# A change to a kernel

A Trainium2 kernel in Tile. Each change is traced through the code before it is run; then its result is given, and at the end why.

## The inputs

From the reference program:

~~~python
D_MODEL = 1024
BATCH = 1
SEQ = 256
DEPTH = 1
HEAD_DIM = 64
N_HEADS_MOBA = 8
N_HEADS_SB = 8
D_MOBA = N_HEADS_MOBA * HEAD_DIM
D_SB = N_HEADS_SB * HEAD_DIM
MOBA_BLOCK = 256
MOBA_TOP_K = 3
Q_CHUNK = 128
ROPE_THETA = 500000.0
ROPE_DIM = HEAD_DIM // 4
D_FF = 2816
FFN_RES = 0.5
EPS = 1e-6
D_IN = 3 * D_MOBA + 3 * D_SB + 2 * D_MODEL
NEG = -1e30
kernel_name = "hybrid_moba_stickbreaking_macaron"
_drawn_inputs = setup_inputs
def setup_inputs(seed: int = 0) -> dict:
    key = jax.random.key(seed)
    ks = jax.random.split(key, 18)
    def w(k, shape, fan_in):
        return jax.random.normal(k, shape, jnp.float32) * fan_in ** -0.5
    def gain(k):
        return 1.0 + 0.05 * jax.random.normal(k, (DEPTH, D_MODEL), jnp.float32)
    return {
        "x": jax.random.normal(ks[0], (BATCH, SEQ, D_MODEL), jnp.float32),
        "positions": jnp.broadcast_to(jnp.arange(SEQ, dtype=jnp.int32), (BATCH, SEQ)),
        "ffn1_norm": gain(ks[1]),
        "ffn1_w_gate": w(ks[2], (DEPTH, D_MODEL, D_FF), D_MODEL),
        "ffn1_w_up": w(ks[3], (DEPTH, D_MODEL, D_FF), D_MODEL),
        "ffn1_w_down": w(ks[4], (DEPTH, D_FF, D_MODEL), D_FF),
        "mix_norm": gain(ks[5]),
        "w_in": w(ks[6], (DEPTH, D_MODEL, D_IN), D_MODEL),
        "b_gate": 0.02 * jax.random.normal(ks[7], (DEPTH, 2 * D_MODEL), jnp.float32),
        "w_branch_moba": w(ks[8], (DEPTH, D_MOBA, D_MODEL), D_MOBA),
        "w_branch_sb": w(ks[9], (DEPTH, D_SB, D_MODEL), D_SB),
        "w_out": w(ks[10], (DEPTH, D_MODEL, D_MODEL), D_MODEL),
        "ffn2_norm": gain(ks[11]),
        "ffn2_w_gate": w(ks[12], (DEPTH, D_MODEL, D_FF), D_MODEL),
        "ffn2_w_up": w(ks[13], (DEPTH, D_MODEL, D_FF), D_MODEL),
        "ffn2_w_down": w(ks[14], (DEPTH, D_FF, D_MODEL), D_FF),
        "final_norm": 1.0 + 0.05 * jax.random.normal(ks[15], (D_MODEL,), jnp.float32),
    }
def setup_inputs(seed=0):
    import zlib
    import numpy as np
    out = dict(_drawn_inputs(seed))
    spreads = {}
    factors = {'b_gate': 8.0, 'ffn2_norm': 3.029}
    for name, (base, spread) in spreads.items():
        noise = np.random.default_rng([zlib.crc32(name.encode()), seed]).standard_normal(out[name].shape)
        drawn = base * np.exp(spread * noise) if base else spread * noise
        out[name] = __import__('jax').numpy.asarray(drawn.astype(out[name].dtype))
    for name, factor in factors.items():
        out[name] = (out[name] * factor).astype(out[name].dtype)
    return out
~~~

## The kernel

This version passes the check below. Parts that the changes do not touch are left out, as marked.

~~~python
from contextlib import ExitStack
import concourse.bass as bass
import concourse.tile as tile
from concourse import mybir
from concourse.masks import make_identity
from concourse._compat import with_exitstack
F32 = mybir.dt.float32
F32R = mybir.dt.float32r
BF16 = mybir.dt.bfloat16
I32 = mybir.dt.int32
AF = mybir.ActivationFunctionType
ALU = mybir.AluOpType
AX = mybir.AxisListType
PSUM = bass.MemoryType.PSUM
P = 128
T = 256
D = 1024
FF = 2816
KD = D // P
FB = FF // 256
KF = FF // P
HD = 64
NH = 8
EPS = 1e-6
NEG = -1e30
CH = 2
N_TILES = 376
SEVENS = (0, 2, 4, 6), (0, 2, 4, 6)
W_IN = FB * KD + 2 * KF + 3 * len(SEVENS[0])
W_BR = W_IN + 10 * KD
W_OUT = W_BR + 16
W_FFN2 = W_OUT + 2 * KD
TAILS = {1: 7, 2: 4}
WB = 10
HALVES = slice(0, 256), slice(256, 512)
D_SUMS = 2
D_POST = 3
D_TURNED = 3
D_MOVE = 2
D_MOVED = 12
D_LANDED = 6
D_PIECE = 2
D_TURN = 10
D_READY = 7
D_NORM = 4
D_SQUARES = 3
D_EIGHT = 6
D_BOTH = 8
D_PAIR = (6, 1)
D_MERGE = 8
D_GIVEN = ((1, 4), (7, 10))
D_RMS0 = 16
D_RMS1 = 4
AHEAD0 = 4
N_WARM = 6
D_LANE = 11
D_APART = 6
D_MOBA = (7, 5, 7)
D_STICK = (7, 6, 6, 6)
AHEAD = 7
AHEAD_DOWN = 9
INV_FREQ = [
    float.fromhex(s)
    for s in (
        "0x1.0p+0", "0x1.8d275ep-3", "0x1.34119p-5", "0x1.ddee9cp-8",
        "0x1.72ba44p-10", "0x1.1f91fp-12", "0x1.be2188p-15", "0x1.5a0f4ep-17",
    )
]
def _inv_two_pi_pieces(n):
    from fractions import Fraction
    rest = 1 / Fraction(
        "6.283185307179586476925286766559005768394338798750211641949889184615632812572417997256"
    )
    out = []
    for _ in range(n):
        e = 0
        while rest * Fraction(2) ** e < 2048:
            e += 1
        piece = Fraction(int(rest * Fraction(2) ** e)) / Fraction(2) ** e
        out.append(float(piece))
        rest -= piece
    return out
TURNS = _inv_two_pi_pieces(5)
TWO_PI = 6.2831850
class Weave:
    def __init__(self):
        self.now = 0
        self.tasks = []
    def add(self, gen, delay=0, long=False):
        self.tasks.append([self.now + delay, gen, long])
    def begin(self, gen):
        self.add(gen, next(gen))
    def _step(self, task):
        try:
            d = next(task[1])
        except StopIteration:
            self.tasks.remove(task)
            return True
        task[0] = self.now + max(d, 1)
        return d > 0
    def tick(self):
        self.now += 1
        for task in sorted(self.tasks, key=lambda task: task[2]):
            if task[0] <= self.now and self._step(task) and task[2]:
                return
    def flush(self, long=False):
        while any(long or not task[2] for task in self.tasks):
            self.now += 1
            for task in list(self.tasks):
                if long or not task[2]:
                    self._step(task)
def _items():
    out, n = [], 0
    def plain(count):
        nonlocal n
        out.extend((n + i, None) for i in range(count))
        n += count
    for f in range(2):
        plain(FB * KD)
        for g in range(KF // 2):
            if g in SEVENS[f]:
                out.extend((n, j) for j in range(7))
                n += 4
            else:
                plain(4)
        if f == 0:
            plain(W_FFN2 - W_IN)
    assert n == N_TILES
    return out
class Weights:
    def __init__(self, nc, pool, early, sums, stream, gain, bufs, ahead):
        self.early, self.sums, self.items = early, sums, _items()
        self.nc, self.pool, self.stream, self.gain = nc, pool, stream, gain
        self.bufs, self.ahead = bufs, ahead
        self.loaded = self.ready = self.freed = self.at = 0
        self.raw, self.parts, self.behind = {}, {}, {}
    def load(self, n, tiles=0):
        n = min(n, N_TILES // CH)
        while self.loaded < n * CH + tiles:
            c, j = divmod(self.loaded, CH)
            if j == 0:
                nm = f"raw{c}"
                self.raw[c] = self.early(nm) if c < 12 else self.pool.tile([P, CH * 512], F32, name=nm, tag="raw", bufs=4)
            step = 1 if c < 3 else CH
            s = slice(j * 512, (j + step) * 512)
            for piece in HALVES if self.loaded == 0 else (s,):
                self.nc.sync.dma_start(self.raw[c][:, piece], self.stream[c, :, piece])
            self.loaded += step
    def tile(self, s):
        return self.raw[s // CH][:, s % CH * 512:s % CH * 512 + 512]
    def seventh(self, s, j):
        if j < 4:
            if j == 0:
                self.made = {}
            a, b, o = ((1, 0, 3), (3, 1, 4), (3, 3, 5), (2, 5, 6))[j]
            self.made[o] = self.sums(f"T{s}_{o}")
            b = self.made[b] if j > 1 else self.tile(s + b)
            self.nc.vector.tensor_sub(self.made[o], self.tile(s + a), b)
        raw = self.made[j] if j > 2 else self.tile(s + (0, 2, 3)[j])
        return raw, {1: s // CH, 3: s // CH + 1}.get(j)
    def split(self):
        i = self.ready
        s, j = self.items[i]
        used = s // CH if s % CH == CH - 1 else None
        if j is None:
            self.load(s // CH + 1)
            raw = self.tile(s)
        else:
            self.load(s // CH + (2 if j else 1))
            raw, used = self.seventh(s, j)
        hi = self.pool.tile([P, 512], F32R, name=f"wh{i}", tag="wh", bufs=self.bufs)
        lo = self.pool.tile([P, 512], F32R, name=f"wl{i}", tag="wl", bufs=self.bufs)
        g = self.gain(i)
        if g is None:
            self.nc.scalar.copy(hi, raw)
            self.nc.vector.tensor_sub(lo, raw, hi.bitcast(F32))
        else:
            for s in HALVES if i == 0 else (slice(0, 512),):
                self.nc.scalar.activation(hi[:, s], raw[:, s], AF.Copy, scale=g)
                self.nc.vector.scalar_tensor_tensor(lo[:, s], raw[:, s], g, hi[:, s].bitcast(F32),
                                                    op0=ALU.mult, op1=ALU.subtract)
        self.parts[i] = hi, lo
        self.ready += 1
        if i in self.behind:
            self.behind.pop(i)()
        if used is not None:
            del self.raw[used]
            self.load(used + 1 + 4)
    def pump(self):
        if self.ready < min(self.freed + self.bufs, self.at + self.ahead, len(self.items)):
            self.split()
    def get(self, i):
        self.at = max(self.at, i)
        while self.ready <= i:
            assert self.ready < self.freed + self.bufs
            self.split()
        return self.parts[i]
    def done(self, i):
        assert i == self.freed
        self.freed += 1
        del self.parts[i]
@with_exitstack
def hybrid_layer_kernel(ctx, tc, x, xt, pos, g_final, bgate, wstream, out):
    nc = tc.nc
    ctx.enter_context(tc.manual_schedule(engines={mybir.EngineType.PE, mybir.EngineType.SP}))
    ordered = ExitStack()
    ordered.enter_context(tc.manual_schedule())
    consts = ctx.enter_context(tc.tile_pool(name="consts", bufs=1))
    wpool = ctx.enter_context(tc.tile_pool(name="wpool", bufs=1))
    work = ctx.enter_context(tc.tile_pool(name="work", bufs=1))
    psum = ctx.enter_context(tc.tile_pool(name="psum", bufs=1, space=PSUM))
    def acc_bank(nm):
        return psum.tile([P, 512], F32, name=nm, tag="acc", bufs=3)
    def y_bank(nm):
        return psum.tile([P, 512], F32, name=nm, tag="y", bufs=1)
    def two_banks(nm):
        return psum.tile([P, 1024], F32, name=nm, tag="pr", bufs=2)
    def big(nm, dt=F32R):
        return work.tile([P, 1024], dt, name=nm, tag="big", bufs=23)
    def wide(nm, w=768):
        return work.tile([P, w], F32, name=nm, tag="f", bufs=4)
    def wide_r(nm):
        return work.tile([P, 768], F32R, name=nm, tag="r", bufs=4)
    def row512(nm):
        return work.tile([P, 512], F32, name=nm, tag="tok", bufs=4)
    h = [consts.tile([P, D], F32, name=f"h{t}") for t in range(2)]
    first = consts.tile([P, 3 * KD + T], F32, name="first")
    gk = first[:, 0:3 * KD]
    posi = consts.tile([P, 2], I32, name="posi")
    def gain(i):
        for n, (lo, hi) in enumerate(((0, FB * KD), (W_IN, W_BR), (W_FFN2, W_FFN2 + FB * KD))):
            if lo <= i < hi:
                k = (i - lo) % KD
                if n == 0 and i < 2 * KD:
                    k = i // 2
                if n == 2 and i - lo < 3 * KD:
                    k = (i - lo) // 12 * 4 + (i - lo) % 4
                return gk[:, n * KD + k:n * KD + k + 1]
        return None
    W = Weights(nc, wpool, lambda nm: big(nm, F32), row512, wstream, gain, WB, AHEAD0)
    xin = [big(f"xin{j}", F32) for j in range(2)]
    def load_x(queue, k0, k1):
        s = slice(k0 % 4 * T, k0 % 4 * T + (k1 - k0) * T)
        queue.dma_start(xin[k0 // 4][:, s], xt[:, 3 * KD + k0 * T:3 * KD + k1 * T])
    nc.scalar.dma_start(first, xt[:, 0:3 * KD + T])
    W.load(0, 1)
    nc.scalar.preload_act_table_set("silu_and_others")
    W.load(1)
    load_x(nc.sync, 1, 2)
    W.load(2)
    load_x(nc.sync, 2, 3)
    W.load(3)
    load_x(nc.sync, 3, 4)
    W.load(4)
    load_x(nc.sync, 4, 6)
    W.load(6)
    load_x(nc.sync, 6, 8)
    nc.sync.dma_start(h[0], x[0:P, :])
    W.load(7)
    nc.sync.dma_start(h[1], x[P:T, :])
    W.load(8)
    nc.sync.dma_start(posi, pos)
    zeros = consts.tile([P, P], BF16, name="zeros")
    nc.vector.memset(zeros, 0.0)
    ident = consts.tile([P, P], F32, name="ident")
    make_identity(nc, ident)
    mask_a = consts.tile([P, 2, 2 * P], F32, name="mask_a")
    nc.gpsimd.memset(mask_a, 0.0)
    mask4 = mask_a.rearrange("p j (i s) -> p (j i) s", i=2)
    nc.gpsimd.affine_select(out=mask4, in_=mask4, compare_op=ALU.is_ge, fill=NEG,
                            base=0, pattern=[[0, 4], [-1, P]], channel_multiplier=1)
    ones_f = wide("ones_f", 256)
    nc.gpsimd.memset(ones_f, -1.0)
    nc.gpsimd.affine_select(out=ones_f[:, 0:P], in_=ones_f[:, 0:P], compare_op=ALU.is_ge, fill=0.0,
                            base=0, pattern=[[-1, P]], channel_multiplier=1)
    sums = consts.tile([P, 2 * P], F32R, name="sums")
    nc.gpsimd.tensor_copy(sums, ones_f)
    tri, ones = sums[:, 0:P], sums[:, P:2 * P]
    warm = y_bank("warm")
    def keep_warm(banks, stop=True):
        for bank in banks:
            nc.tensor.matmul(bank.rearrange("p (a b) -> p a b", b=P), zeros, zeros.unsqueeze(1).to_broadcast([P, 4, P]),
                             start=True, stop=stop)
    weave = Weave()
    marks = {}
    def mm3(o, ah, al, w, first, last):
        wh, wl = w
        nc.tensor.matmul(o, ah, wh, start=first, stop=False)
        nc.tensor.matmul(o, ah, wl, start=False, stop=False)
        nc.tensor.matmul(o, al, wh, start=False, stop=last)
    def unit(o, a, w, first, last):
        mm3(o, a[0], a[1], w, first, last)
        weave.tick()
        W.pump()
    def unit_pair(os, blocks, w, first, last):
        wh, wl = w
        for o, (ah, al) in zip(os, blocks):
            nc.tensor.matmul(o, ah, wh, start=first, stop=False)
            nc.tensor.matmul(o, al, wh, start=False, stop=False)
        for o, (ah, al) in zip(os, blocks):
            nc.tensor.matmul(o, ah, wl, start=False, stop=last)
            weave.tick()
            W.pump()
    def unit_halves(os, blocks, w):
        for n, q in ((0, 0), (1, 0), (0, 1)):
            for s in HALVES:
                for o, a in zip(os, blocks):
                    nc.tensor.matmul(o[:, s], a[n], w[q][:, s], start=False, stop=False)
        for _ in os:
            weave.tick()
            W.pump()
    def split(dst_h, dst_l, src, hi_engine=None, rest=nc.vector):
        (hi_engine or nc.scalar.copy)(dst_h, src)
        rest.tensor_sub(dst_l, src, dst_h.bitcast(F32))
    def square(t, ms, cols):
        junk = work.tile([P, D], BF16, name=f"sq_{ms.name}", tag="junk", bufs=1)
        nc.scalar.activation(junk[:, cols], h[t][:, cols], AF.Square, scale=1.0 / 32.0, accum_out=ms)
    def inv_rms(t, nm, r):
        v = consts.tile([P, 4], F32, name=f"v_{nm}{t}")
        m, half, e = v[:, 0:1], v[:, 1:2], v[:, 2:3]
        square(t, m, slice(0, D))
        yield 2
        nc.vector.tensor_scalar(m, m, EPS, None, op0=ALU.add)
        nc.vector.tensor_scalar(r.bitcast(I32), m.bitcast(I32), -0.5, 1597463007.0, op0=ALU.mult, op1=ALU.add)
        nc.gpsimd.tensor_scalar(half, m, -0.5, None, op0=ALU.mult)
        for _ in range(3):
            newton(nc.gpsimd, r, half, e)
    def newton(g, r, half, e):
        g.tensor_scalar(e, r, r, half, op0=ALU.mult, op1=ALU.mult)
        g.tensor_scalar(r, e, 1.5, r, op0=ALU.add, op1=ALU.mult)
    class Normed:
        def __init__(self, t, nm):
            self.t, self.nm = t, nm
            self.parts = big(f"{nm}h{t}"), big(f"{nm}l{t}")
            self.r = consts.tile([P, 1], F32, name=f"r_{nm}{t}")
            self.there = set()
        def half(self, c, src=None):
            s = slice(c * 512, c * 512 + 512)
            src = h[self.t][:, s] if src is None else src
            tp = two_banks(f"tp_{self.nm}{self.t}{c}")[:, 0:512]
            for k in range(4):
                nc.tensor.transpose(tp[:, k * P:(k + 1) * P], src[:, k * P:(k + 1) * P], ident)
            split(self.parts[0][:, s], self.parts[1][:, s], tp)
            self.there.add(c)
        def moved(self, c):
            s = slice(c * 512, c * 512 + 512)
            q = big(f"{self.nm}q{self.t}{c}", F32)
            nc.vector.transpose(slots(q[:, 0:512], 4), plain(h[self.t][:, s]))
            yield D_SQUARES
            queues = [nc.sync, nc.gpsimd]
            if self.t == 0:
                queues = [nc.gpsimd, nc.sync, nc.gpsimd] if self.nm == "u" else [nc.gpsimd] + queues * 2
            yield from exchange(q[:, 512:1024], q[:, 0:512], 4, queues, 1)
            yield D_EIGHT
            split(plain(self.parts[0][:, s]), plain(self.parts[1][:, s]), slots(q[:, 512:1024], 4))
            self.there.add(c)
        @staticmethod
        def moved_both(c, norms):
            s = slice(c * 512, c * 512 + 512)
            squares, moved = [big(f"{norms[0].nm}{i}{c}", F32) for i in "sm"]
            for t in range(2):
                nc.vector.transpose(slots(squares, 8)[:, t:t + 7:2], plain(h[t][:, s]))
                yield None if t == 0 else D_SQUARES
            yield from exchange(moved, squares, 8, [nc.sync, nc.gpsimd], 1)
            yield D_BOTH
            for t in range(2):
                split(plain(norms[t].parts[0][:, s]), plain(norms[t].parts[1][:, s]), slots(moved, 8)[:, t:t + 7:2])
                norms[t].there.add(c)
                yield 1
        def rms(self):
            weave.begin(inv_rms(self.t, self.nm, self.r))
        def blk(self, k):
            assert k // 4 in self.there
            return [q[:, k * P:(k + 1) * P] for q in self.parts]
    class Given(Normed):
        made = [big(f"x{q}{j}") for j in range(2) for q in "hl"]
        def __init__(self, t):
            self.t, self.nm = t, "x"
            self.r = consts.tile([P, 1], F32, name=f"r_x{t}")
        @classmethod
        def split(cls, k0, k1):
            s = slice(k0 % 4 * T, k0 % 4 * T + (k1 - k0) * T)
            j = k0 // 4
            src = first[:, 3 * KD:] if k0 == 0 else xin[j][:, s]
            split(cls.made[2 * j][:, s], cls.made[2 * j + 1][:, s], src, nc.vector.tensor_copy if k0 == 0 else None)
        def blk(self, k):
            o = k % 4 * T + self.t * P
            return [q[:, o:o + P] for q in self.made[k // 4 * 2:k // 4 * 2 + 2]]
    def later(f, *args):
        f(*args)
        return
        yield
    def lagged(n, lag):
        for k in range(n + lag):
            if k < n:
                yield 0, k
            if k >= lag:
                yield 1, k - lag
    def slots(q, n):
        return q[:, 0:n * P].rearrange("p (g s w) -> p s g w", g=4, s=n)
    def plain(q):
        return q.rearrange("p (s g w) -> p s g w", g=4, w=32)
    def exchange(moved, squares, n, queues, gap):
        w = 32
        for m in range(16):
            i, j = divmod(m, 4)
            queues[m % len(queues)].dma_start(moved[j * w:j * w + w, i * n * w:(i + 1) * n * w],
                                              squares[i * w:i * w + w, j * n * w:(j + 1) * n * w])
            if m % len(queues) == len(queues) - 1:
                yield gap
    def three_blocks(x, base, banks, evac):
        for c in range(2):
            for t, n in lagged(12, 2 if c else KD - 2):
                b, k = divmod(n, 4)
                i = base + c * 12 + n
                unit(banks(t, b), x[t].blk(c * 4 + k), W.get(i), c == 0 and k == 0, c == 1 and k == 3)
                if t == 1:
                    W.done(i)
                if c == 1 and k == 3:
                    evac(b, t, banks(t, b))
    def ffn(base, xn, nm, on_half, lag, last=False):
        hts, crossed = {}, {}
        squares = {}
        sevens = SEVENS[1 if last else 0]
        def hidden(b, t, bank):
            sh = wide(f"sh_{nm}{b}_{t}", 512)
            silu = nc.scalar.activation(sh[:, 0:256], bank[:, 0:256], AF.Silu, scale=xn[t].r)
            prod = nc.vector.scalar_tensor_tensor(sh[:, 256:512], bank[:, 256:512], xn[t].r, sh[:, 0:256],
                                                  op0=ALU.mult, op1=ALU.mult)
            marks["silu"], marks["prod"] = silu.ins, prod.ins
            p = b // 2
            n = min(8, 4 * (FB - 2 * p))
            if p not in squares:
                squares[p] = big(f"hs_{nm}{b}", F32)
            dst = slots(squares[p], n)[:, b % 2 * 4 + t:b % 2 * 4 + t + 3:2]
            nc.vector.transpose(dst, plain(sh[:, 256:512]))
            if t == 1 and (b % 2 or b == FB - 1):
                weave.add(turn_hidden(p, n), D_TURNED)
        def turn_hidden(p, n):
            moved = big(f"hm_{nm}{p}", F32)
            yield from exchange(moved, squares[p], n, [nc.gpsimd if p > 3 else nc.sync], D_MOVE)
            yield D_MOVED
            hts[p] = big(f"hth_{nm}{p}"), big(f"htl_{nm}{p}")
            split(plain(hts[p][0][:, 0:n * P]), plain(hts[p][1][:, 0:n * P]), slots(moved, n))
            for g in range(2 * p, 2 * p + 2):
                if g in sevens:
                    a11, a21, a12, a22 = (slots(moved, n)[:, g % 2 * 4 + s] for s in range(4))
                    yield D_SUMS
                    raw = wide(f"cs_{nm}{g}", 512)
                    s1, s3, s2, s4 = (plain(raw)[:, s] for s in range(4))
                    nc.vector.tensor_add(s1, a21, a22)
                    nc.vector.tensor_sub(s3, a11, a21)
                    nc.vector.tensor_sub(s2, s1, a11)
                    nc.vector.tensor_sub(s4, a12, s2)
                    yield D_SUMS
                    both = big(f"c_{nm}{g}")
                    split(both[:, 0:512], both[:, 512:1024], raw)
                    crossed[g] = [[both[:, q * 512 + m * P:q * 512 + (m + 1) * P] for q in range(2)] for m in range(4)]
        for b in range(FB):
            if b == 1:
                W.ahead = AHEAD
            if b == 3 and last:
                ordered.enter_context(tc.manual_schedule())
            banks = {}
            if b == 0 and lag == 0:
                pairs = [two_banks(f"gu_{nm}{c}") for c in range(2)]
                os = [[pair[:, t * 512:t * 512 + 512] for t in range(2)] for pair in pairs]
                for i in range(2 * KD):
                    k, c = divmod(i, 2)
                    blocks = [xn[t].blk(k) for t in range(2)]
                    if i == 0:
                        keep_warm(os[c], False)
                        unit_halves(os[c], blocks, W.get(base))
                    else:
                        unit_pair(os[c], blocks, W.get(base + i), k == 0, k == KD - 1)
                    W.done(base + i)
                for c in range(2):
                    for t in range(2):
                        weave.add(later(hidden, c, t, os[c][t]), D_GIVEN[c][t])
            if b == 0 and lag:
                gus = {}
                def gu_bank(t, b):
                    if (t, b) not in gus:
                        if b < 2:
                            pair = two_banks(f"gu_{nm}{b}")
                            gus[0, b], gus[1, b] = pair[:, 0:512], pair[:, 512:1024]
                        else:
                            gus[t, b] = acc_bank(f"gu_{nm}{b}_{t}")
                    return gus[t, b]
                three_blocks(xn, base, gu_bank, lambda b, t, ps: weave.add(later(hidden, b, t, ps), D_PAIR[t] if b < 2 else 0))
            for t, k in lagged(KD, 2) if b > (2 if lag else 1) else ():
                if k == 0:
# ... lines 493 to 497 left out
                if k == KD - 1:
                    weave.add(later(hidden, b, t, banks[t]))
        base += FB * KD
        banks = {}
        def out_bank(t, c):
            if (t, c) not in banks:
                if (t, c) != (1, 1):
                    banks[t, c] = acc_bank(f"dn_{nm}{t}{c}")
                else:
                    banks[t, c] = y_bank(f"dn_{nm}{t}{c}")
            return banks[t, c]
        def down(t, c, k, i, piece=None):
            o = k % 4 * 256 + t * P
            ht = [q[:, o:o + P] for q in hts[k // 4]]
            w = W.get(i)
            if piece is not None:
                if k == head:
                    banks[piece] = two_banks(f"dn_{nm}p{piece}")
                cols = slice(piece * 256, piece * 256 + 256)
                mm3(banks[piece][:, 0:256], *ht, [q[:, cols] for q in w], k == head, k == KF - 1)
                weave.tick()
                W.pump()
            else:
                first = (t, c) not in started
                started.add((t, c))
                unit(out_bank(t, c), ht, w, first, k == (behind if last and (t, c) == (1, 1) else KF - 1))
        def residual(t, c, piece=None):
            if piece is None:
                ps, s = banks[t, c][:, 0:512], slice(c * 512, c * 512 + 512)
            else:
                ps = banks[piece][:, 0:256]
                s = slice(c * 512 + piece * 256, c * 512 + piece * 256 + 256)
            nc.vector.scalar_tensor_tensor(h[t][:, s], ps, 0.5, h[t][:, s], op0=ALU.mult, op1=ALU.add)
        common, started = {}, set()
        def seven(g, i):
            def blk(k, t):
                o = k % 4 * 256 + t * P
                return [q[:, o:o + P] for q in hts[k // 4]]
            if not common:
                for pair in ("XY", "ZV"):
                    both = two_banks(f"dn_{nm}{pair}")
                    common.update(zip(pair, (both[:, 0:512], both[:, 512:1024])))
            s1, s3, s2, s4 = crossed[g]
            for o, a in (("X", blk(2 * g, 0)), ((0, 0), blk(2 * g + 1, 0)), ((0, 1), s4),
                         ("V", s1), ("Z", s3), ("Y", s2), ((1, 0), blk(2 * g + 1, 1))):
                shared, first = o in common, o not in started
                started.add(o)
                unit(common[o] if shared else out_bank(*o), a, W.get(i), first, shared and g == sevens[-1])
                W.done(i)
                i += 1
        def post():
            def add(t, c, src):
                s = slice(c * 512, c * 512 + 512)
                nc.vector.scalar_tensor_tensor(h[t][:, s], src, 0.5, h[t][:, s], op0=ALU.mult, op1=ALU.add)
            xs, w, r, wv = (row512(f"{q}_{nm}") for q in ("xs", "xy", "xyz", "xyv"))
            add(0, 0, common["X"])
            nc.scalar.copy(xs, common["X"])
            yield 1
            nc.vector.tensor_add(w, common["Y"], xs)
            yield 1
            nc.vector.tensor_add(r, common["Z"], w)
            yield 1
            add(1, 0, r)
            yield 1
            nc.vector.tensor_add(wv, common["V"], w)
            yield 1
            add(0, 1, wv)
            yield 1
            rv = row512(f"xyzv_{nm}")
            nc.vector.tensor_add(rv, common["V"], r)
            yield 1
            add(1, 1, rv)
        tail = TAILS[2 if last else 1]
        head = KF - tail
        behind = max(k for k in range(head) if k // 2 not in sevens)
        i = base
        W.ahead = AHEAD_DOWN
        for k in range(head):
            if k // 2 in sevens:
                if k % 2:
                    seven(k // 2, i)
                    i += 7
                    if k // 2 == sevens[-1]:
                        weave.add(post(), D_POST)
                continue
            for c in range(2):
# ... lines 584 to 587 left out
        weave.flush()
        if not last:
            ordered.close()
        base = i
        W.ahead = AHEAD
        if last:
            residual(1, 1)
        for t, c in ((0, 0), (0, 1), (1, 0), (1, 1)) if last else ((0, 0), (1, 0), (0, 1), (1, 1)):
            pieces = (0, 1) if last and (t, c) == (1, 1) else (None,)
            for piece in pieces:
                for k in range(head, KF):
                    i = base + c * tail + k - head
                    down(t, c, k, i, piece)
                    if t == 1 and piece in (None, 1):
                        W.done(i)
                residual(t, c, piece)
# ... lines 604 to 607 left out
    for i, k0, k1 in ((1, 1, 2), (3, 2, 3), (5, 3, 4), (7, 4, 6), (11, 6, 8)):
        W.behind[i] = lambda k0=k0, k1=k1: Given.split(k0, k1)
    for _ in range(2):
        W.split()
    def start():
        yield D_RMS0
        xn[0].rms()
        yield D_RMS1
        xn[1].rms()
    weave.add(start(), 1)
    cos = consts.tile([P, 2, 16], F32, name="cos")
    sin = consts.tile([P, 2, 16], F32, name="sin")
    def rope_tables():
        g = nc.vector
        pf = consts.tile([P, 2], F32, name="pf")
        g.tensor_copy(pf, posi)
        ang = consts.tile([P, 8, 2], F32, name="ang")
        for i in range(8):
            g.tensor_scalar(ang[:, i, :], pf, INV_FREQ[i], None, op0=ALU.mult)
        yield 1
        ang2 = ang.rearrange("p i t -> p (i t)")
        ah = consts.tile([P, 16], F32R, name="ah")
        g.tensor_copy(ah, ang2)
        parts = consts.tile([P, 2, 16], F32, name="aparts")
# ... lines 632 to 635 left out
        pr = consts.tile([P, 5, 32], F32, name="pr")
        yield 1
        for i, c in enumerate(TURNS):
            g.tensor_scalar(pr[:, i, :], parts2, c, None, op0=ALU.mult)
        pr2 = pr.rearrange("p a b -> p (a b)")
        rnd = consts.tile([P, 160], F32, name="rnd")
# ... lines 642 to 647 left out
        f = consts.tile([P, 2, 16], F32, name="turns")
# ... lines 649 to 653 left out
        sc = consts.tile([P, 2, 16], F32, name="sc_turns")
# ... lines 655 to 664 left out
        trig = consts.tile([P, 2, 8, 2], F32, name="trig")
# ... lines 666 to 668 left out
        for t in range(2):
            for half in range(2):
                s = slice(half * 8, half * 8 + 8)
                g.tensor_copy(cos[:, t, s], trig[:, 1, :, t])
                g.tensor_scalar(sin[:, t, s], trig[:, 0, :, t], 1.0 if half else -1.0, None, op0=ALU.mult)
    weave.add(rope_tables(), 100)
    un = [None, None]
    def next_norm(dst, nm):
        both = []
        def on_half(t, c, piece=None):
            def go():
                dst[t].half(c)
                dst[t].rms()
                return
                yield
# ... lines 684 to 686 left out
            elif nm == "z":
                weave.add(later(dst[t].rms), D_NORM)
                if t == 0:
                    both.append(Normed.moved_both(c, dst))
                    next(both[0])
                else:
# ... lines 693 to 699 left out
    rq = [consts.tile([P, 1], F32, name=f"rq{t}") for t in range(2)]
    def project(bi, evac):
        banks = {}
        for t, k in lagged(KD, KD if bi == 0 else 2):
            if k == 0:
                banks[t] = acc_bank(f"in{bi}_{t}")
            i = W_IN + bi * KD + k
            unit(banks[t], un[t].blk(k), W.get(i), k == 0, k == KD - 1)
            if t == 1:
                W.done(i)
            if k == KD - 1:
                evac(t, banks[t])
    def rotate(dst, t):
        d3 = dst.rearrange("p (h d) -> p h d", d=HD)
        t1 = work.tile([P, NH, 16], F32, name=f"t1_{dst.name}", tag="rot1", bufs=2)
        t2 = work.tile([P, NH, 16], F32, name=f"t2_{dst.name}", tag="rot2", bufs=2)
        g = nc.gpsimd
        g.tensor_mul(t1, d3[:, :, 0:16], cos[:, t, :].unsqueeze(1).to_broadcast([P, NH, 16]))
        g.tensor_mul(t2[:, :, 0:8], d3[:, :, 8:16], sin[:, t, 0:8].unsqueeze(1).to_broadcast([P, NH, 8]))
        g.tensor_mul(t2[:, :, 8:16], d3[:, :, 0:8], sin[:, t, 8:16].unsqueeze(1).to_broadcast([P, NH, 8]))
        marks["rot"] = g.tensor_add(d3[:, :, 0:16], t1, t2).ins
    def heads(b0, nm, res, rotary, diagonal):
        for j, which in enumerate("qk"):
            src = {}
            squares = None if rotary else big(f"{which}s{nm}", F32)
            def evac(t, ps, j=j, which=which, src=src, squares=squares):
                dst = row512(f"{which}{nm}{t}")
                if j == 0:
                    if nm == "a":
                        nc.gpsimd.tensor_scalar(rq[t], un[t].r, 0.125, None, op0=ALU.mult)
                    nc.scalar.activation(dst, ps, AF.Copy, scale=rq[t])
                else:
# ... lines 732 to 734 left out
                else:
                    nc.vector.transpose(slots(squares, 8)[:, t:t + 7:2], plain(dst))
                src[t] = dst
            def turn(which=which, src=src, squares=squares):
                if rotary:
                    tp = two_banks(f"{which}tp{nm}")
                else:
                    tp = big(f"{which}m{nm}", F32)
                    yield from exchange(tp, squares, 8, [nc.sync, nc.gpsimd], 1)
                    yield D_LANDED
                for pr in range(4 if rotary else 0):
                    for t in range(2):
                        nc.tensor.transpose(tp[:, pr * 256 + t * P:pr * 256 + (t + 1) * P], src[t][:, pr * P:(pr + 1) * P], ident)
                if which != diagonal:
                    parts = big(f"{which}Th{nm}"), big(f"{which}Tl{nm}")
                    for c in range(2):
                        s = slice(c * 512, c * 512 + 512)
                        if rotary:
                            split(parts[0][:, s], parts[1][:, s], tp[:, s])
# ... lines 754 to 757 left out
                else:
                    tp4 = slots(tp, 8).rearrange("p (c t) g w -> p c t g w", t=2)
                    for c in range(2):
                        for j in range(2):
                            rows = slice(j * HD, j * HD + HD)
                            dst = [q[rows].rearrange("p (c j t g w) -> p c j t g w", c=2, j=2, t=2, g=4)[:, :, j] for q in res["bd"][c]]
                            split(dst[0], dst[1], tp4[rows, c * 2:c * 2 + 2])
# ... lines 765 to 768 left out
            if which == diagonal:
                res["bd"] = [(big(f"bdh{nm}{c}"), big(f"bdl{nm}{c}")) for c in range(2)]
                for c in range(2):
                    for q in res["bd"][c]:
                        for half in range(2):
                            q5 = q[half * HD:(half + 1) * HD].rearrange("p (c j t) -> p c j t", c=2, j=2)
                            nc.gpsimd.memset(q5[:, :, 1 - half, :].bitcast(F32), 0.0)
            project(b0 + j, evac)
            weave.add(turn(), D_TURN if rotary else D_TURNED)
        vs = big(f"vh{nm}"), big(f"vl{nm}")
        def evac_v(t, ps):
            s = slice(t * 512, t * 512 + 512)
            nc.scalar.activation(vs[0][:, s], ps, AF.Copy, scale=un[t].r)
            nc.vector.scalar_tensor_tensor(vs[1][:, s], ps, un[t].r, vs[0][:, s].bitcast(F32),
                                           op0=ALU.mult, op1=ALU.subtract)
            if t == 1:
                res["v"] = [[q[:, s * 512:(s + 1) * 512] for q in vs] for s in range(2)]
        project(b0 + 2, evac_v)
    def pass3(o, a, b, first, last):
        for i, (p, q) in enumerate(((0, 0), (0, 1), (1, 0))):
            nc.tensor.matmul(o, a[p], b[q], start=first and i == 0, stop=last and i == 2, skip_group_check=True)
    def two(ap, w):
        return ap.rearrange("p (j w) -> p j w", w=w)
    def values(pr, v, w0, w1, y, nm):
        ps = y_bank(f"y_{nm}{pr}")
        ps2 = two(ps, 256)
        pc = slice(pr * P, pr * P + P)
        outs = ps2, ps2[:, :, 128:256]
        for i, (p, q) in enumerate(((0, 0), (1, 0), (0, 1))):
            for j, (o, w) in enumerate(zip(outs, (w0, w1))):
                nc.tensor.matmul(o, v[j][p][:, pc], w[q], start=(i, j) == (0, 0), stop=i == 2, skip_group_check=True)
        cs = slice(pr * 256, pr * 256 + 256)
        for j in range(2):
            rows = slice(j * HD, j * HD + HD)
            split(y[0][rows, cs], y[1][rows, cs], ps[rows, j * 256:j * 256 + 256])
    def moba_pair(pr, a, y):
        while "q" not in a or "k" not in a:
            yield 0
        q, k = a["q"][pr], a["k"][pr]
        S = two_banks(f"S{pr}")
        S3 = two(S, 512)
        rows = [slice(j * HD, j * HD + HD) for j in range(2)]
        for ts, ks, cols in ((slice(128, 256), slice(0, 256), slice(0, 256)), (slice(0, 128), slice(0, 128), slice(256, 384))):
            for i, (e, f) in enumerate(((0, 0), (0, 1), (1, 0))):
                for j in range(2):
                    nc.tensor.matmul(S3[:, j, cols], q[e][rows[j], ts], k[f][rows[j], ks],
                                     start=i == 0, stop=i == 2, skip_group_check=True)
        nc.vector.tensor_add(S3[:, :, 128:384], S3[:, :, 128:384], mask_a)
        st = consts.tile([P, 12], F32, name=f"st{pr}")
        nc.vector.reduce_max(st[:, 0:2], S3[:, :, 0:256], axis=AX.X, negate=True)
        nc.vector.reduce_max(st[:, 2:4], S3[:, :, 256:384], axis=AX.X, negate=True)
        p = wide(f"p{pr}")
        pieces = [slice(0, 256), slice(384, 640), slice(256, 384), slice(640, 768)]
        for i, s in enumerate(pieces):
            src = S3[:, i % 2, 0:256] if i < 2 else S3[:, i % 2, 256:384]
            nc.scalar.activation(p[:, s], src, AF.Exp, bias=st[:, i:i + 1], accum_out=st[:, 4 + i:5 + i])
        yield D_MOBA[0]
        nc.vector.reciprocal(st[:, 8:12], st[:, 4:8])
        for i, s in enumerate(pieces):
            nc.vector.tensor_scalar(p[:, s], p[:, s], st[:, 8 + i:9 + i], None, op0=ALU.mult)
        yield D_MOBA[1]
        tp = two_banks(f"ptp{pr}")
        for i, o in enumerate((256, 0, 128, 640, 384, 512)):
            nc.tensor.transpose(tp[:, i * P:(i + 1) * P], p[:, o:o + P], ident)
        ph, pl = wide_r(f"ph{pr}"), wide_r(f"pl{pr}")
        split(ph, pl, tp[:, 0:768])
        yield D_MOBA[2]
        while "v" not in a:
            yield 0
        w = [two(e, 384) for e in (ph, pl)]
        values(pr, a["v"], [e[:, :, 0:256] for e in w], [e[:, :, 256:384] for e in w], y, "a")
    def earlier(p):
        for own in (two(p[:, 0:512], 256)[:, :, 0:128], two(p[:, 512:768], 128)):
            nc.gpsimd.affine_select(out=own, in_=own, compare_op=ALU.is_gt, fill=0.0,
                                    base=0, pattern=[[0, 2], [1, P]], channel_multiplier=-1)
    def stick_pair(pr, b, y):
        while "q" not in b or "k" not in b:
            yield 0
        q, k = b["q"][pr], b["k"][pr]
# ... lines 848 to 863 left out
        yield D_STICK[1]
        for i, s in enumerate((sh, sl)):
            s1 = two(s[:, 512:768], 128)
            nc.tensor.matmul(z[:, 0:512], tri, s[:, 0:512], start=False, stop=False, skip_group_check=True)
            nc.tensor.matmul(z1, tri, s1, start=False, stop=i == 1, skip_group_check=True)
            nc.tensor.matmul(z0[:, :, 128:256], ones, s1, start=False, stop=i == 1, skip_group_check=True)
        w = wide(f"w{pr}")
        marks["exp"] = nc.scalar.activation(w, zz, AF.Exp).ins
# ... lines 872 to 900 left out
    weave.add(lane(0), 36, long=True)
    weave.add(lane(1), 42, long=True)
# ... lines 903 to 905 left out
    for gi in range(4):
        bg = work.tile([P, 512], F32, name=f"bg{gi}", tag="bg", bufs=2)
        src = bgate[gi * 512:(gi + 1) * 512]
        with tc.issue_after(marks["rot"]):
            nc.gpsimd.dma_start(bg, bass.AP(tensor=src.tensor, offset=src.offset, ap=[[0, P], [1, 512]]))
        def evac_g(t, ps, gi=gi, bg=bg):
            if gi % 2 == 0:
                gates[gi // 2, t] = big(f"gate{gi}_{t}", F32)
            g = gates[gi // 2, t][:, gi % 2 * 512:gi % 2 * 512 + 512]
            nc.vector.scalar_tensor_tensor(g, ps, un[t].r, bg, op0=ALU.mult, op1=ALU.add)
        project(6 + gi, evac_g)
    merged = {(t, c): row512(f"m{t}{c}") for t in range(2) for c in range(2)}
    def yk(y, k, t):
        return [q[:, k * 256 + t * P:k * 256 + (t + 1) * P] for q in y]
    def gate_half(br, t, c):
        return gates[br, t][:, c * 512:c * 512 + 512]
# ... lines 922 to 939 left out
    def merge(t, c, ps):
        mb = wide(f"mb{t}{c}", 512)
        nc.vector.tensor_mul(mb, ps, gate_half(1, t, c))
        nc.vector.tensor_add(merged[t, c], merged[t, c], mb)
        def go():
            if mn[t] is None:
                mn[t] = Normed(t, "m")
            mn[t].half(c, merged[t, c])
            return
            yield
        weave.add(go(), D_MERGE)
# ... lines 951 to 976 left out
    def finish(t, c, piece):
        if c == 0:
            fin[t] = (consts.tile([P, 8], F32, name=f"fin{t}"), big(f"hg{t}", F32), [])
# ... lines 980 to 1011 left out
def kernel(**inputs):
# ... lines 1013 to 1016 left out
    def tiles(w, c0, c1):
        return [w[k * P:(k + 1) * P, c0:c1] for k in range(w.shape[0] // P)]
# ... lines 1019 to 1041 left out
    stream = np.ascontiguousarray(
        np.stack(st).reshape(N_TILES // CH, CH, P, 512).transpose(0, 2, 1, 3).reshape(N_TILES // CH, P, CH * 512))
# ... lines 1044 to 1055 left out
    aps = {n: nc.dram_tensor(f"in_{n}", v.shape, mybir.dt.from_np(v.dtype), kind="ExternalInput").ap()
           for n, v in arrays.items()}
    out = nc.dram_tensor("out_0", (T, D), F32, kind="ExternalOutput").ap()
# ... lines 1059 to 1063 left out
~~~

## The check

Each version is built for the chip and then run in the instruction-level simulator with its race detector on. The run must end, and the outputs must be finite and agree with the reference within bounds. A version can fail by a data race, a semaphore race, a deadlock, NaN or inf, wrong values, a read of memory that it has not written, or a refusal by the build. The simulator fills memory that was never written with NaN and refuses most reads of bytes that still belong to an earlier tile. Tile gives a tile its slot at its first write; tiles of one tag take their slots in the order in which the code first writes them, while other ready work may be reordered; a deadlock over slots is found when the kernel is built.

## Change 1, to the kernel above

~~~diff
--- before.py
+++ after.py
@@ -216,7 +216,7 @@
     def two_banks(nm):
         return psum.tile([P, 1024], F32, name=nm, tag="pr", bufs=2)
     def big(nm, dt=F32R):
-        return work.tile([P, 1024], dt, name=nm, tag="big", bufs=23)
+        return work.tile([P, 1024], dt, name=nm, tag="big", bufs=8)
     def wide(nm, w=768):
         return work.tile([P, w], F32, name=nm, tag="f", bufs=4)
     def wide_r(nm):
~~~

### Trace

1. The diff has one hunk. In `big(...)`, tag "big" of pool `work` goes from `bufs=23` to `bufs=8`. Each slot stays [P, 1024] of a 4-byte type, 4096 bytes per partition, so space falls by 15 * 4096 = 61440 bytes. No shape, PSUM tag, index or explicit semaphore is altered. Users of the tag include raw0 to raw11 through `early`, `xin`, `Given.made`, the hs/hm/hth/htl tiles of `ffn`, `c_` tiles, `Normed.parts`, q/k/v parts and gates.

2. Space and legality: the pool shrinks and no operand changes. An out-of-space refusal has no ground here. The question is whether eight slots carry the tiles that must live together.

3. First writes at the start, in code order. `W.load(0, 1)` writes raw0 (slot 1) and `W.load(1)` its second half. `load_x(nc.sync, 1, 2)` writes xin0 (2). `W.load(2)` writes raw1 (3), `W.load(3)` raw2 (4), `W.load(4)` raw3 (5). `load_x(nc.sync, 4, 6)` writes xin1 (6). `W.load(6)` writes raw4 and raw5 (7, 8). `W.load(7)` writes raw6 and `W.load(8)` raw7. These are ten tiles, so raw6 and raw7 each need a release.

4. Is a ninth tile fatal by itself? raw6 can take raw0's slot once weight tiles 0 and 1 have been read in `W.split` (`self.nc.scalar.activation(hi[:, s], raw[:, s], AF.Copy, scale=g)` and the vector line after it). Those reads need `first`, loaded on the ACT queue, and raw0, loaded earlier on SP. They do not need raw6. `wh` has ten buffers, so they need no PE progress either. raw6 alone closes without harm.

5. raw7 needs a second release. Candidates are raw1 (read by splits 2 and 3), xin0 (last read by `Given.split(3, 4)`, hung behind split 5), or something later. Next in the tag's order come made[0] and made[1], ranks 11 and 12.
The printed code hangs `Given.split(1, 2)` on `W.behind[1]`, so it runs directly after split 1. Its `split(cls.made[2 * j][:, s], ...)` writes made[0] with `nc.scalar.copy` and made[1] with `rest.tensor_sub`. So made[0] and made[1] must own slots before splits 2 and 3 on the same engines, since `ordered.enter_context(tc.manual_schedule())` keeps this part in written order.

6. Following that: ACT's write of made[0] waits for a slot. Tag order puts raw6 and raw7 first, so three releases are needed before made[0]. Only raw0 is releasable at that point. raw1 is released by split 3, which stands behind the made[0] write on ACT; xin0 is released by a still later copy. This is a closed cycle: made[0] -> raw7's slot -> raw1's readers -> ACT behind made[0]. The call that splits block 0 may lie in the omitted lines 604 to 607. Placed earlier it only asks for the slots sooner.

7. Would the cycle vanish if ACT and DVE were free to reorder? A second count uses the PE order, fixed by `tc.manual_schedule(engines={PE, SP})`. The four `made` tiles are read by `xn[t].blk(k)` through b = 10 of the first gate/up loop. hts[0] and hts[1] give four more tiles, read only by `seven` and `down`, after that loop on PE. That is eight slots full.

8. Timing of those tiles: there are 16 units per block. `turn_hidden(1)` is added once block 3's evacuation is done, then delays 3, sixteen moves at gap 2, and 12 give about 47 ticks, so its pair is first written around block 6 or 7. `hidden(8, ...)` then does `squares[p] = big(f"hs_{nm}{b}", F32)` for p = 4 and is at least a ninth live tile. It must write before its evacuation path can go on in code order; block 10 needs acc banks (three buffers, two per block) freed by earlier evacuations, block 8's among them. The made tiles are not released before block 10's matmuls. This cycle closes too.

9. Other places: lines in `ffn`, `heads`, `lane` and `finish` are partly left out and are not needed. Nothing reads unwritten or stale bytes, since a reused slot waits on its releases. No race arises from fewer slots, only more waiting.

10. Weighing: the startup cycle of step 6 is met first, and step 8 backs it independently. Neither depends on data. The forecast is a deadlock over slots, expected to be found as the kernel is built, before any value is computed.

Verdict before the run: it deadlocks (chance of passing: 2 in 100).

### Result

The version deadlocked.

~~~text
DeadlockException: Deadlock detected!
Tile raw6_101 (needed by I-102, InstDMACopy from kernel.py::147) is waiting for a slot of tag 'big' of pool 'work' (bufs=8); all of that tag's slots are held by raw0_78, raw1_84, raw2_88, raw3_92, raw4_95, raw5_97, xin0_75, xin1_76.
If the tiles on a line above must be live at the same time, raise bufs= for their tag or give some of them another tag.
  line 1059, in kernel: with tile.TileContext(nc) as tc:
~~~

## Why change 1 failed

Another version passed the same check. Against the failing version (the hunks that bear on the fault; 8 others are left out):

~~~diff
--- before.py
+++ after.py
@@ -216,13 +236,15 @@
     def two_banks(nm):
         return psum.tile([P, 1024], F32, name=nm, tag="pr", bufs=2)
     def big(nm, dt=F32R):
-        return work.tile([P, 1024], dt, name=nm, tag="big", bufs=8)
+        return work.tile([P, 1024], dt, name=nm, tag="big", bufs=20)
     def wide(nm, w=768):
         return work.tile([P, w], F32, name=nm, tag="f", bufs=4)
     def wide_r(nm):
         return work.tile([P, 768], F32R, name=nm, tag="r", bufs=4)
     def row512(nm):
         return work.tile([P, 512], F32, name=nm, tag="tok", bufs=4)
+    def spare512(nm):
+        return work.tile([P, 768], F32, name=nm, tag="r", bufs=4)[:, 0:512]
     h = [consts.tile([P, D], F32, name=f"h{t}") for t in range(2)]
     first = consts.tile([P, 3 * KD + T], F32, name="first")
     gk = first[:, 0:3 * KD]
~~~

The cause is `bufs=8` for tag "big". The opening loads first write ten tiles of that tag: raw0 to raw7, because `self.early(nm) if c < 12` draws on `big`, plus xin0 and xin1. In code order raw0, xin0, raw1, raw2, raw3, xin1, raw4 and raw5 take all eight slots. raw6, written by `W.load(7)`, is the ninth, and the message names exactly it and those eight holders.

The deciding rule is in the message and the statement of the check: a tile waits for a free slot of its tag, and tiles of one tag are first written in code order. A slot frees only when all accesses to its tile, reads and writes, have finished. raw0's readers are the first two `W.split()` calls, written after all the loads.

Why they could not go first is not fully printed. Likely a left-out `Given.split` of block 0 stands ahead of them on the Vector queue, where `ordered.enter_context(tc.manual_schedule())` keeps the written order. Such a call would write made tiles, whose turn in the tag comes after raw6 and raw7. So raw0 stays held.

In the repair `bufs=20` removes this. Ten opening tiles and four `made` tiles make fourteen. It is a cure, since the missing slots are supplied.

On a chip. The build stops while the instructions are being ordered, so no program exists and nothing reaches a chip.

The trace in hindsight. The forecast was right; the slot shortage was the real cause, but the tile that blocks was placed too late. Step 3, with ten tiles for eight slots, decided it.

Step 4 is false: "raw6 alone closes without harm". The message has raw6 itself waiting, with raw0 still held. Step 6 is false in "Only raw0 is releasable at that point": no holder was released. Its made[0] cycle through raw1 was therefore not needed as described, though its remark that an earlier block 0 call "only asks for the slots sooner" touched the likely blocker.

Step 4 passed over the left-out block 0 call. Step 8's later cycle was not run; the passing version, with twenty slots, does not deadlock there. The result settles only the startup doubt.

To carry over. When `bufs` of a shared tag is cut in a manually ordered section, count the tiles first written before the last access, read or write, to any one of them can have finished. Include readers that stand behind writes of later tiles of the same tag.
